# A change to a kernel

A Trainium2 kernel in raw Bass. Each change is traced through the code before it is run; then its result is given, and at the end why.

## The inputs

From the reference program:

~~~python
D_MODEL = 1024
BATCH = 1
SEQ = 128
DEPTH = 1
DEC_BATCH = 1
DEC_SEQ = 1024
PAST_LEN = 128
GRID_W = 64
POOL_GROUPS = 4
POOL_GROUP_DIM = D_MODEL // 8
POOL_DIM = POOL_GROUPS * POOL_GROUP_DIM
POOL_WINDOWS = (2, 4, 8, 16)
DN_HEADS = 8
DN_HEAD_DIM = D_MODEL // DN_HEADS
DN_DIM = DN_HEADS * DN_HEAD_DIM
CONV_K = 5
CHUNK = 64
N_BRANCH = 2
N_EXPERTS = 16
EXPERT_DIM = D_MODEL
EC_FACTOR = 2
EPS = 1e-6
OFF_POOL = 0
OFF_Q = OFF_POOL + POOL_DIM
OFF_K = OFF_Q + DN_DIM
OFF_V = OFF_K + DN_DIM
OFF_G = OFF_V + DN_DIM
OFF_BETA = OFF_G + DN_DIM
OFF_ALPHA = OFF_BETA + 2 * DN_HEADS
OFF_MERGE = OFF_ALPHA + 2 * DN_HEADS
IN_COLS = OFF_MERGE + N_BRANCH * D_MODEL
kernel_name = "hybrid_pool_deltanet_ec_diffusion_step"
_drawn_inputs = setup_inputs
def setup_inputs(seed: int = 0) -> dict:
    key = jax.random.key(seed)
    ks = jax.random.split(key, 26)
    f32 = jnp.float32
    def nrm(k, shape, scale):
        return jax.random.normal(k, shape, f32) * scale
    st_shape = (DEC_BATCH, DEPTH, DN_HEADS, DN_HEAD_DIM, DN_HEAD_DIM)
    a_log = jnp.log(jax.random.uniform(ks[10], (DEPTH, 2, DN_HEADS), f32, 1.0, 16.0))
    dt = jax.random.uniform(ks[11], (DEPTH, 2, DN_HEADS), f32, 1e-3, 1e-1)
    dt_bias = dt + jnp.log(-jnp.expm1(-dt))
    return {
        "x_prompt": nrm(ks[0], (BATCH, SEQ, D_MODEL), 1.0),
        "x_sample": nrm(ks[1], (DEC_BATCH, DEC_SEQ, D_MODEL), 1.0),
        "state_dn_fwd": nrm(ks[2], st_shape, 0.5),
        "state_dn_bwd": nrm(ks[3], st_shape, 0.5),
        "c": nrm(ks[4], (DEC_BATCH, D_MODEL), 1.0),
        "c_ctx": nrm(ks[5], (D_MODEL,), 1.0),
        "ada_w": nrm(ks[6], (DEPTH, D_MODEL, 6 * D_MODEL), 0.02),
        "ada_b": nrm(ks[7], (DEPTH, 6 * D_MODEL), 0.02),
        "norm1_g": 1.0 + nrm(ks[8], (DEPTH, D_MODEL), 0.05),
        "norm2_g": 1.0 + nrm(ks[9], (DEPTH, D_MODEL), 0.05),
        "w_in": nrm(ks[12], (DEPTH, D_MODEL, IN_COLS), D_MODEL ** -0.5),
        "pool_w": nrm(ks[13], (DEPTH, POOL_GROUPS, POOL_GROUP_DIM, POOL_GROUP_DIM), POOL_GROUP_DIM ** -0.5),
        "pool_scale": 1.0 + nrm(ks[14], (DEPTH, POOL_DIM), 0.1),
        "pool_proj": nrm(ks[15], (DEPTH, POOL_DIM, D_MODEL), POOL_DIM ** -0.5),
        "dn_conv": nrm(ks[16], (DEPTH, CONV_K, 3 * DN_DIM), CONV_K ** -0.5),
        "dn_a_log": a_log,
        "dn_dt_bias": dt_bias,
        "dn_onorm_g": 1.0 + nrm(ks[17], (DEPTH, DN_HEAD_DIM), 0.05),
        "dn_proj": nrm(ks[18], (DEPTH, DN_DIM, D_MODEL), DN_DIM ** -0.5),
        "w_out": nrm(ks[19], (DEPTH, D_MODEL, D_MODEL), D_MODEL ** -0.5),
        "router_w": nrm(ks[20], (DEPTH, D_MODEL, N_EXPERTS), D_MODEL ** -0.5),
        "exp_w_gate": nrm(ks[21], (DEPTH, N_EXPERTS, D_MODEL, EXPERT_DIM), D_MODEL ** -0.5),
        "exp_w_up": nrm(ks[22], (DEPTH, N_EXPERTS, D_MODEL, EXPERT_DIM), D_MODEL ** -0.5),
        "exp_w_down": nrm(ks[23], (DEPTH, N_EXPERTS, EXPERT_DIM, D_MODEL), EXPERT_DIM ** -0.5),
        "final_norm_g": 1.0 + nrm(ks[24], (D_MODEL,), 0.05),
    }
def setup_inputs(seed=0):
    import zlib
    import numpy as np
    out = dict(_drawn_inputs(seed))
    spreads = {}
    factors = {'state_dn_fwd': 6.441,
     'state_dn_bwd': 5.19,
     'norm2_g': 3.198,
     'pool_scale': 2.74,
     'dn_onorm_g': 7.294}
    for name, (base, spread) in spreads.items():
        noise = np.random.default_rng([zlib.crc32(name.encode()), seed]).standard_normal(out[name].shape)
        drawn = base * np.exp(spread * noise) if base else spread * noise
        out[name] = jnp.asarray(drawn.astype(out[name].dtype))
    for name, factor in factors.items():
        out[name] = (out[name] * factor).astype(out[name].dtype)
    return out
~~~

## The kernel

This version passes the check below. Parts that the changes do not touch are left out, as marked.

~~~python
from contextlib import ExitStack
import numpy as np
import concourse.bass as bass
from concourse import mybir
ALU = mybir.AluOpType
ACT = mybir.ActivationFunctionType
F32 = mybir.dt.float32
F16 = mybir.dt.float16
U32 = mybir.dt.uint32
AX_X = mybir.AxisListType.X
P = 128
D = 1024
KD = D // P
CTX, LAT = 128, 1024
T = CTX + LAT
NT = T // P
H = 8
NG = 4
WINDOWS = (2, 4, 8, 16)
GRID_W = 64
GRID_H = LAT // GRID_W
# ... lines 22 to 27 left out
OFF_POOL = 0
# ... lines 29 to 40 left out
ROW_ADA_B, ROW_NORM1, ROW_PSCALE, ROW_ONORM, ROW_CCTX, ROW_C = 0, 48, 56, 60, 61, 69
N_ROWS = 77
# ... lines 43 to 51 left out
def build(nc, a, out_p, out_s, out_sf, out_sb, dbg=None, stop=99):
    ctx = ExitStack()
    with ctx:
        sems = {}
        def sem(name):
            if name not in sems:
                sems[name] = ctx.enter_context(nc.semaphore(name))
            return sems[name]
        def reach(step):
            return sem(next(f"{e}_once" for e, steps in ONCE.items() if step in steps)), 1
        def at_step(step):
            e = next(e for e, steps in ONCE.items() if step in steps)
            return sem(f"{e}_once"), ONCE[e].index(step) + 1
        WORDS = (nc.sbuf_usable_end - nc.sbuf_base) // 4 - 64
        arena = ctx.enter_context(nc.sbuf_tensor("arena", [P, WORDS], F32))
        banks = [ctx.enter_context(nc.psum_tensor(f"bank{i}", [P, 512], F32)) for i in range(8)]
        at_word = [0]
        def take(n):
            o = at_word[0]
            at_word[0] += n
            assert at_word[0] <= WORDS, (at_word[0], WORDS)
            return arena[:, o:o + n]
        mod_dram = nc.dram_tensor("mod_dram", (2, 6 * D), F32).ap()
        b_dram = nc.dram_tensor("b_dram", (H * P, T), F32).ap()
        g_dram = nc.dram_tensor("g_dram", (2 * H, T), F32).ap()
        h2_dram = nc.dram_tensor("h2_dram", (T, D), F32).ap()
        x2_dram = nc.dram_tensor("x2_dram", (T, D), F32).ap()
# ... lines 79 to 82 left out
        cols = take(N_ROWS)
# ... lines 84 to 93 left out
        hT3 = hT.rearrange("p (k t) -> p k t", k=KD)
# ... lines 95 to 99 left out
        at_word[0] = BT_AT
        x_all = take(NT * D).rearrange("p (t d) -> p t d", t=NT)
        at_word[0] = HEADS_AT
# ... lines 103 to 116 left out
        def sync1(sp):
# ... lines 118 to 120 left out
            for src, row in ((ada_rows, ROW_ADA_B), (a["norm1_g"].rearrange("l (r p) -> (l r) p", p=P), ROW_NORM1),
# ... lines 122 to 125 left out
                sp.dma_start(rows_in[row:row + src.shape[0], :], src).then_inc(sem("consts_in"), 16)
            sp.dma_start(convr_in[0:CONV_ROWS, :], a["dn_conv"].rearrange("l t (j p) -> (l t j) p", p=P)).then_inc(sem("consts_in"), 16)
            sp.dma_start(mod_rows[0:2, :], a["ada_b"].to_broadcast([2, 6 * D])).then_inc(sem("adab_in"), 16)
# ... lines 129 to 169 left out
        def modulate_x(act):
            act.wait_ge(*at_step("modT_ready"))
            for j, (c, k, half_) in enumerate(H_USES):
                act.wait_ge(sem("xT_filled"), j + 1)
                n, at = (CTX, 0) if c == 0 else (512, CTX + 512 * half_)
                nc.scalar.activation(hT3[:, k, at:at + n], banks[2 + j % HB][:, 0:n], ACT.Identity,
                                     scale=amp3[:, c, k:k + 1], bias=modT3[:, c, k:k + 1]).then_inc(sem("hT_drained"), 1)
# ... lines 177 to 183 left out
        def sync3(sp):
            sp.dma_start(w_bd, a["w_in"][0].rearrange("(k p) n -> p k n", p=P)[:, :, OFF_BETA:OFF_MERGE]).then_inc(sem("bd_in"), 16)
            sp.dma_start(bias_rows, a["dn_dt_bias"].rearrange("l d h -> l (d h)").to_broadcast([P, 2 * H])).then_inc(sem("bd_in"), 16)
            sp.dma_start(alog_rows, a["dn_a_log"].rearrange("l d h -> l (d h)").to_broadcast([P, 2 * H])).then_inc(sem("bd_in"), 16)
# ... lines 188 to 229 left out
        def act1(act):
# ... lines 231 to 238 left out
            nc.scalar.activation(small[:, 20:20 + NT], small[:, 8:8 + NT], ACT.Sqrt, scale=1.0 / D, bias=eps_c).then_inc(*reach("x_std"))
# ... lines 240 to 245 left out
            nc.scalar.activation(tab["tmp2"], tab["tmp2"], ACT.Exp, scale=-1.0).then_inc(sem("act_order"), 1)
# ... lines 247 to 252 left out
        def dve1(dve):
# ... lines 254 to 269 left out
            for t in range(NT):
                nc.vector.tensor_scalar(x_all[:, t, :], x_all[:, t, :], small[:, 8 + t:9 + t], None, ALU.mult).then_inc(sem("xn_ready"), 1)
# ... lines 272 to 296 left out
            nc.vector.tensor_scalar(tab["g"], tab["g"], -1.0, None, ALU.mult).then_inc(*reach("g_ready"))
# ... lines 298 to 316 left out
        at_word[0] = BT_AT
        w_head = [take(KD * P).rearrange("p (k n) -> p k n", k=KD) for _ in range(4)]
# ... lines 319 to 333 left out
        S = [[take(P) for _ in range(2)] for _ in range(2)]
        scan = dm_flat[0][:, 0:6 * P].rearrange("p (s d c) -> p s d c", s=3, d=2)
        orow = small[:, 8:8 + NT]
        TRI = (banks[0:3], banks[3:6])
# ... lines 338 to 350 left out
        def drained_sem(d, name):
            return sem(f"drained{d}_{'dve' if (d, name) in BY_DVE else 'act'}")
# ... lines 353 to 364 left out
        SPAN = ((0, CTX), (CTX, 512), (CTX + 512, 512))
        UNITS = 12
        LEVELS_AT = 52
        MATS = (3, 0, 2, 1)
        LT_AT = 5 * KD + 4
        def unit_count(h, u):
            return UNITS * (h + 1) + u - 2
        def project(pe, h, i0, i1):
            for i in range(i0, i1):
                u, k = i // KD, i % KD
                at, n = SPAN[u % 3]
                m = MATS[u // 3]
                if k == 0:
                    if u % 3 == 0:
                        pe.wait_ge(sem(f"w_in{m}"), 16 * (h + 1 if m == 3 else h + 2))
                    if not (isinstance(h, int) and h == -1 and u < 5):
                        pe.wait_ge(sem("pj_drained"), unit_count(h, u) - 2)
                ins = nc.tensor.matmul(banks[6 + u % 2][:, 0:n], w_head[m][:, k, :], hT3[:, k, at:at + n], start=(k == 0), stop=(k == KD - 1))
                if k == KD - 1:
                    ins.then_inc(sem("pj_filled"), 1)
        SPANS_RAW = (PAD, LAT0 + PAD, LAT0 + PAD + 512)
        SPANS_CONV = (0, LAT0, LAT0 + 512)
        def evac_unit(act, h, u):
            n = SPAN[u % 3][1]
            act.wait_ge(sem("pj_filled"), unit_count(h, u))
            if u < 3:
                dst = gateT[:, SPANS_CONV[u]:SPANS_CONV[u] + n]
            else:
                at = SPANS_RAW[u % 3]
                dst = raw[MATS[u // 3]][:, at:at + n]
            nc.scalar.activation(dst, banks[6 + u % 2][:, 0:n], ACT.Copy).then_inc(sem("pj_drained"), 1)
        def load_w(sp, h, j):
            off = (OFF_Q, OFF_K, OFF_V, OFF_G)[j]
            sp.dma_start(w_head[j], a["w_in"][0].rearrange("(k p) n -> p k n", p=P)[:, :, bass.ds(off + h * P, P)]).then_inc(sem(f"w_in{j}"), 16)
        def load_decay_and_state(sp, h):
            for d in range(2):
                sp.dma_start(grow[d], g_dram[bass.ds(h + d * H, 1), :].to_broadcast([P, T])).then_inc(sem(f"grow_in{d}"), 16)
                sp.dma_start(S[d][1], (a["state_dn_fwd"], a["state_dn_bwd"])[d].rearrange("b l h k v -> (b l h k) v")[bass.ds(h * P, P), :]).then_inc(sem(f"S_in{d}"), 16)
        def store_states(sp, h):
            for d in range(2):
                sp.wait_ge(sem(f"S_upd{d}"), h * (NT + 1) + 2)
# ... lines 406 to 409 left out
        def sync4(sp):
            sp.wait_ge(sem("scan_done"), 1)
            sp.dma_start(small[0:1, 29:32], a["consts"][0][0:1, 0:3]).then_inc(sem("b_out"), 16)
            for j in range(4):
                load_w(sp, 0, j)
            load_decay_and_state(sp, 0)
            with sp.Fori(0, H - 1) as h:
                sp.wait_ge(sem("pj_filled"), unit_count(h - 1, UNITS - 1))
                for j in range(3):
                    load_w(sp, h + 1, j)
                sp.wait_ge(sem("pj_filled"), unit_count(h, 2))
                load_w(sp, h + 1, 3)
                store_states(sp, h)
# ... lines 423 to 430 stand in the diff
            pe.wait_ge(sem("scan_done"), h + 1)
            for d, name in enumerate(("nq", "nk")):
                pe.wait_ge(sem("sq_ready"), 2 * h + d + 1)
                for b, (at, n) in enumerate(SPAN):
                    nc.tensor.matmul(TRI[d][b][:, 0:n], ones, dm_flat[d][:, at:at + n], start=True, stop=True).then_inc(sem(f"filled{d}"), 1)
                fill(*((24, 32), (32, 40))[d])
            for d, name in ((1, "vT"), (0, "kT")):
                pe.wait_ge(sem("k_normed" if d == 0 else "v_ready"), h + 1)
                for g in range(3):
                    drained(pe, h, d, name, g)
                    for i in range(3):
                        last = nc.tensor.transpose(TRI[d][g][:, i * P:(i + 1) * P], (kT, vT)[d][:, tcol(3 * g + i):tcol(3 * g + i) + P], ident)
                    last.then_inc(sem(f"filled{d}"), 1)
            for d, name in enumerate(("kk", "kq")):
                if d == 1:
                    pe.wait_ge(sem("q_normed"), h + 1)
                for g in range(3):
                    drained(pe, h, d, name, g)
                    for i in range(3):
                        at = tcol(3 * g + i)
                        last = nc.tensor.matmul(TRI[d][g][:, i * P:(i + 1) * P], kT[:, at:at + P], (kT, qT)[d][:, at:at + P], start=True, stop=True)
                    last.then_inc(sem(f"filled{d}"), 1)
            fill(5 * KD, LT_AT)
            for d in range(2):
                for g in range(3):
                    pe.wait_ge(sem("lt_ready"), 6 * h + 3 * d + g + 1)
                    drained(pe, h, d, "LT", g)
                    for i in range(3):
                        last = nc.tensor.transpose(TRI[d][g][:, i * P:(i + 1) * P], Yf[d][:, 3 * g + i, :], ident)
                    last.then_inc(sem(f"filled{d}"), 1)
            def turn(d, name, src):
                for g in range(3):
                    drained(pe, h, d, name, g)
                    for i in range(3):
                        last = nc.tensor.transpose(TRI[d][g].bitcast(F16)[:, i * P:(i + 1) * P], src[d][:, 3 * g + i, :], ident_h)
                    last.then_inc(sem(f"filled{d}"), 1)
            def products(d, name, terms):
                for g in range(3):
                    drained(pe, h, d, name, g)
                    for i in range(3):
                        for n, (lhs, rhs) in enumerate(terms):
                            last = nc.tensor.matmul(TRI[d][g][:, i * P:(i + 1) * P], lhs if lhs.shape[1] == P else lhs[:, 3 * g + i, :],
# ... lines 473 to 479 left out
            for lv, b in enumerate(LEVELS):
# ... lines 481 to 501 left out
            for t in range(NT):
                for d in range(2):
                    s, ti = S[d][min(t, 1)], tile_at(d, t)
                    at = tcol(ti)
                    pe.wait_ge(sem(f"S_upd{d}"), h * (NT + 1) + t + 1)
                    if t == 1:
                        pe.wait_ge(sem(f"S_in{d}"), 16 * h + 16)
                    nc.tensor.matmul(TRI[d][0][:, 0:P], kT[:, at:at + P], s, start=True, stop=True).then_inc(sem(f"kS_filled{d}"), 1)
# ... lines 510 to 512 left out
                for d in range(2):
                    pe.wait_ge(sem(f"R_ready{d}"), h * NT + t + 1)
                    nc.tensor.matmul(TRI[d][1][:, 0:P], Yf[d][:, tile_at(d, t), :], scan[:, 0, d, :], start=True, stop=True).then_inc(sem(f"vn_filled{d}"), 1)
                if (t, 1) in scan_fills:
                    fill(slot, slot + 1)
                    slot += 1
                for d in range(2):
                    s, ti = S[d][min(t, 1)], tile_at(d, t)
                    pe.wait_ge(sem(f"vn_ready{d}"), h * NT + t + 1)
                    nc.tensor.matmul(TRI[d][0][:, 0:P], ktok[:, ti, :], scan[:, 2, d, :], start=True, stop=True)
                    if t > 0:
                        pe.wait_ge(sem(f"o_drained{d}"), h * NT + t)
                    nc.tensor.matmul(TRI[d][2][:, 0:P], grow[d][:, ti * P:(ti + 1) * P], s, start=True, stop=False)
                    nc.tensor.matmul(TRI[d][2][:, 0:P], attnT[d][:, ti, :], scan[:, 1, d, :], start=False, stop=True).then_inc(sem(f"o_filled{d}"), 1)
# ... lines 527 to 533 stand in the diff
                for i in range(3):
                    last = nc.tensor.transpose(TRI[0][g][:, i * P:(i + 1) * P], kq[0][:, 3 * g + i, :], ident)
                last.then_inc(sem("filled0"), 1)
        def flat(x, g):
            return x[:, 3 * g:3 * g + 3, :].rearrange("p t c -> p (t c)")
        def body_act(act, h, last_h=False):
            evac = (lambda u: None) if last_h else (lambda u: evac_unit(act, h, u))
            def silu(j):
                if j < 3:
                    act.wait_ge(sem("conv_done"), 3 * h + MATS.index(j))
                else:
                    act.wait_ge(sem("pj_drained"), unit_count(h, 2))
                for n, at in ((CTX, 0), (LAT, LAT0)):
                    last = nc.scalar.activation(qkvg[j][:, at:at + n], qkvg[j][:, at:at + n], ACT.Silu)
# ... lines 548 to 551 left out
                else:
                    last.then_inc(sem("qk_silu"), 1)
                    act.wait_ge(sem("qk_silu"), 2 * h + j + 1)
                    nc.scalar.activation(dm_flat[j][:, 0:CTX], qkvg[j][:, 0:CTX], ACT.Square)
                    nc.scalar.activation(dm_flat[j][:, CTX:T], qkvg[j][:, LAT0:LAT0 + LAT], ACT.Square).then_inc(sem("sq_ready"), 1)
            silu(0)
            silu(2)
            act.wait_ge(sem("scan_done"), h + 1)
# ... lines 560 to 565 left out
            for d in range(2):
                for b, (at, n) in enumerate(SPAN):
                    filled(act, h, d, ("nq", "nk")[d], b)
                    nc.scalar.activation(dm_flat[d][:, at:at + n], TRI[d][b][:, 0:n], ACT.Ln, bias=eps_c).then_inc(sem(f"drained{d}_act"), 1)
            for d in (1, 0):
                all_drained(act, h, d, ("nq", "nk")[d])
                nc.scalar.activation(dm_flat[d], dm_flat[d], ACT.Exp, scale=-0.5, bias=qscale_c if d == 0 else 0.0).then_inc(sem("rnorm"), 1)
            evac(4)
            for g in range(3):
                filled(act, h, 0, "kT", g)
                nc.scalar.activation(flat(ktok, g), TRI[0][g][:, 0:384], ACT.Copy).then_inc(sem("drained0_act"), 1)
            act.wait_ge(sem("b_out"), 16 * h + 16)
            for d in range(2):
                for g in range(3):
                    filled(act, h, d, ("kk", "kq")[d], g)
                    nc.scalar.activation(kq_flat[d][:, g * 384:(g + 1) * 384], TRI[d][g][:, 0:384], ACT.Copy).then_inc(sem(f"drained{d}_act"), 1)
# ... lines 582 to 586 left out
            for d in range(2):
                for g in range(3):
                    act.wait_ge(sem("nl_masked"), 6 * h + 3 * d + g + 1)
                    nc.scalar.activation(flat(nL[d], g), flat(Yf[d], g), ACT.Copy).then_inc(sem("nL_ready"), 1)
            evac(5)
            def copy(d, name, dst, dt=F32):
                for g in range(3):
                    filled(act, h, d, name, g)
                    src = TRI[d][g] if dt == F32 else TRI[d][g].bitcast(dt)
                    nc.scalar.activation(flat(dst[d], g), src[:, 0:384], ACT.Copy).then_inc(sem(f"drained{d}_act"), 1)
# ... lines 597 to 606 left out
            for t in range(NT):
                for d in range(2):
# ... lines 609 to 611 left out
                    nc.scalar.activation(scan[:, 1, d, :], TRI[d][1][:, 0:P], ACT.Copy).then_inc(sem(f"vn_ready{d}"), 1)
                for d in range(2):
                    act.wait_ge(sem(f"o_filled{d}"), h * NT + t + 1)
                    nc.scalar.activation(kq[d][:, tile_at(d, t), :], TRI[d][2][:, 0:P], ACT.Copy).then_inc(sem(f"o_drained{d}"), 1)
# ... lines 616 to 618 left out
            nc.scalar.activation(orow, orow, ACT.Ln, scale=1.0 / P, bias=eps_c).then_inc(sem("o_ln"), 1)
            act.wait_ge(sem("o_ln"), h + 1)
            nc.scalar.activation(orow, orow, ACT.Exp, scale=-0.5).then_inc(sem("o_rstd"), 1)
        def conv_tap(dve, h, j, tap):
            if tap == 0:
                dve.wait_ge(sem("pj_drained"), unit_count(h - 1, 3 * MATS.index(j) + 2))
            else:
                dve.wait_ge(sem("tap_done"), h * (3 * (TAPS - 1)) + (MATS.index(j) - 1) * (TAPS - 1) + tap)
# ... lines 627 to 632 left out
        def body_dve(dve, h, last_h=False):
            for tap in range(TAPS):
                conv_tap(dve, h, 1, tap)
            for d, name in ((1, "k_normed"), (0, "q_normed")):
                dve.wait_ge(sem("rnorm"), 2 * h + 2 - d)
                nc.vector.tensor_tensor(qkvg[d][:, 0:CTX], qkvg[d][:, 0:CTX], dm_flat[d][:, 0:CTX], ALU.mult)
                nc.vector.tensor_tensor(qkvg[d][:, LAT0:LAT0 + LAT], qkvg[d][:, LAT0:LAT0 + LAT], dm_flat[d][:, CTX:T], ALU.mult).then_inc(sem(name), 1)
            for g in range(3):
                filled(dve, h, 1, "vT", g)
                nc.vector.tensor_copy(flat(vtok, g), TRI[1][g][:, 0:384]).then_inc(sem("drained1_dve"), 1)
# ... lines 643 to 649 left out
            for d in range(2):
                dve.wait_ge(sem("decay_masked"), 2 * h + d + 1)
                all_drained(dve, h, 0, "kk")
                for g in range(3):
                    nc.vector.tensor_tensor(Yf[d][:, 3 * g:3 * g + 3, :], kq[0][:, 3 * g:3 * g + 3, :], dm[d][:, 3 * g:3 * g + 3, :], ALU.mult).then_inc(sem("lt_ready"), 1)
            for d in range(2):
                nc.vector.tensor_copy(Xs[d], ident_h.unsqueeze(1).to_broadcast([P, NT, P])).then_inc(sem("X_eye"), 1)
            for d in range(2):
                for g in range(3):
                    filled(dve, h, d, "LT", g)
                    nc.vector.tensor_tensor(Yf[d][:, 3 * g:3 * g + 3, :], TRI[d][g][:, 0:384].rearrange("p (t c) -> p t c", t=3),
                                            tab["nbeta"][:, 3 * g:3 * g + 3, bass.ds(h + d * H, 1)].to_broadcast([P, 3, P]), ALU.mult).then_inc(sem(f"drained{d}_dve"), 1)
            for d in range(2):
                dve.wait_ge(sem("grow_exp"), 2 * h + d + 1)
                nc.vector.tensor_tensor(grow[d][:, 0:CTX], qT[:, 0:CTX], grow[d][:, 0:CTX], ALU.mult)
                nc.vector.tensor_tensor(grow[d][:, CTX:T], qT[:, LAT0:LAT0 + LAT], grow[d][:, CTX:T], ALU.mult).then_inc(sem("qd_ready"), 1)
            dve.wait_ge(sem("X_eye"), 2 * h + 2)
            for d in range(2):
                for g in range(3):
                    dve.wait_ge(sem("nL_ready"), 6 * h + 3 * d + g + 1)
                    alone(dve)
                    nc.vector.copy_predicated(Xs[d][:, 3 * g:3 * g + 3, :], masks[:, d, 0, :].unsqueeze(1).to_broadcast([P, 3, P]), nL[d][:, 3 * g:3 * g + 3, :]).then_inc(sem("X_init"), 1)
            def copy1(name):
                for g in range(3):
                    filled(dve, h, 1, name, g)
                    nc.vector.tensor_copy(flat(Zs[1], g), TRI[1][g][:, 0:384]).then_inc(sem("drained1_dve"), 1)
            for lv, b in enumerate(LEVELS):
                copy1(f"Z{b}")
                for d in range(2):
                    for g in range(3):
                        filled(dve, h, d, f"P{b}", g)
                        alone(dve)
                        nc.vector.copy_predicated(Ys[d][:, 3 * g:3 * g + 3, :], masks[:, 1 - d, lv + 1, :].unsqueeze(1).to_broadcast([P, 3, P]),
                                                  TRI[d][g][:, 0:384].rearrange("p (t c) -> p t c", t=3)).then_inc(sem(f"drained{d}_dve"), 1)
            copy1("res")
            for d in range(2):
                for g in range(3):
                    filled(dve, h, d, "fix", g)
                    nc.vector.tensor_tensor(flat(Yf[d], g), TRI[d][g][:, 0:384], flat(Ys[d], g), ALU.add).then_inc(sem(f"drained{d}_dve"), 1)
            for d in range(2):
                dve.wait_ge(sem("vb_ready"), 2 * h + d + 1)
            for t in range(NT):
                for d in range(2):
                    ti = tile_at(d, t)
                    dve.wait_ge(sem(f"kS_filled{d}"), h * NT + t + 1)
                    nc.vector.scalar_tensor_tensor(scan[:, 0, d, :], TRI[d][0][:, 0:P], tab["nbeg"][:, ti, bass.ds(h + d * H, 1)],
                                                   vb[d][:, ti, :], ALU.mult, ALU.add).then_inc(sem(f"R_ready{d}"), 1)
                if not last_h:
                    conv_tap(dve, h + 1, 2 * (t // TAPS), t % TAPS)
                for d in range(2):
# ... lines 700 to 702 left out
                    nc.vector.scalar_tensor_tensor(s, s, tab["dl"][:, ti, bass.ds(h + d * H, 1)], TRI[d][0][:, 0:P], ALU.mult, ALU.add).then_inc(sem(f"S_upd{d}"), 1)
# ... lines 704 to 708 left out
            nc.vector.tensor_tensor(kq[0], kq[0], orow.unsqueeze(2).to_broadcast([P, NT, P]), ALU.mult).then_inc(sem("o_normed"), 1)
            on = cols[:, ROW_ONORM:ROW_ONORM + 1]
            dve.wait_ge(sem("gate_ready"), h + 1)
            for g in range(3):
                filled(dve, h, 0, "oT", g)
                if g == 0:
                    nc.vector.scalar_tensor_tensor(kq_flat[1][:, 0:P], TRI[0][0][:, 0:P], on, gateT[:, 0:P], ALU.mult, ALU.mult)
                    nc.vector.scalar_tensor_tensor(kq_flat[1][:, P:3 * P], TRI[0][0][:, P:3 * P], on, gateT[:, LAT0:LAT0 + 2 * P], ALU.mult, ALU.mult).then_inc(sem("drained0_dve"), 1)
                else:
                    at = tcol(3 * g)
                    nc.vector.scalar_tensor_tensor(kq_flat[1][:, 3 * g * P:(3 * g + 3) * P], TRI[0][g][:, 0:3 * P], on, gateT[:, at:at + 3 * P], ALU.mult, ALU.mult).then_inc(sem("drained0_dve"), 1)
            nc.vector.memset(small[:, 5:6], 0.0).then_inc(sem("b_ready"), 1)
            nc.vector.memset(small[:, 3:4], 0.0).then_inc(sem("scan_done"), 1)
            for d in range(2):
                dve.wait_ge(sem(f"S_out{d}"), 16 * h + 16)
                nc.vector.memset(S[d][0], 0.0).then_inc(sem(f"S_upd{d}"), 1)
        def dve4_first(dve):
# ... lines 726 to 733 left out
            nc.vector.memset(small[:, 3:4], 0.0).then_inc(sem("scan_done"), 1)
            dve.wait_ge(sem("scan_done"), 1)
            for d in range(2):
                nc.vector.memset(S[d][0], 0.0).then_inc(sem(f"S_upd{d}"), 1)
        def body_pool(pool, h):
# ... lines 739 to 750 left out
            for d in range(2):
                pool.wait_ge(sem("decay_masked"), 2 * h + d + 1)
                all_drained(pool, h, 1, "kq")
                nc.gpsimd.tensor_tensor(attnT[d], kq[1], dm[d], ALU.mult).then_inc(sem("attn_ready"), 1)
# ... lines 755 to 757 left out
            for d in range(2):
                all_drained(pool, h, 1, "vT")
                nc.gpsimd.tensor_tensor(vb[d], vtok, tab["beta"][:, :, bass.ds(h + d * H, 1)].to_broadcast([P, NT, P]), ALU.mult).then_inc(sem("vb_ready"), 1)
# ... lines 761 to 764 left out
            nc.gpsimd.tensor_tensor(kq[1], kq[0], kq[0], ALU.mult).then_inc(sem("o_squared"), 1)
        def prologue_pe(pe):
            pe.wait_ge(sem("scan_done"), 1)
            project(pe, -1, 3 * KD, 12 * KD)
            project(pe, 0, 0, 2 * KD)
        def prologue_act(act):
            act.wait_ge(sem("scan_done"), 1)
# ... lines 772 to 776 left out
        def _(sp):
# ... lines 778 to 783 left out
        def _(pe):
# ... lines 785 to 793 left out
        def _(act):
# ... lines 795 to 802 left out
        def _(dve):
# ... lines 804 to 815 left out
        def _(pool):
            if stop >= 4:
                with pool.Fori(0, H) as h:
                    body_pool(pool, h)
            from_later["gpsimd"](pool)
def later(nc, a, v, out_p, out_s, dbg, stop):
    alone, reach, at_step = v["alone"], v["reach"], v["at_step"]
    sem, take, at_word, banks, arena = v["sem"], v["take"], v["at_word"], v["banks"], v["arena"]
    ident, cols, modT3, small, eps_c = v["ident"], v["cols"], v["modT3"], v["small"], v["eps_c"]
    hT3, bT = v["hT3"], v["bT"]
    bT3 = bT.rearrange("p (k t) -> p k t", k=KD)
    HEADS_AT, BT_AT, PERSIST = v["HEADS_AT"], v["BT_AT"], v["PERSIST"]
    mod_dram, h2_dram, x2_dram = v["mod_dram"], v["h2_dram"], v["x2_dram"]
    w_in3 = a["w_in"][0].rearrange("(k p) n -> p k n", p=P)
    COLS = ((0, CTX), (CTX, 512), (CTX + 512, 512))
# ... lines 831 to 837 stand in the diff
    HALO = WINDOWS[-1] // 2
    GWP, GHP = GRID_W + 2 * HALO, GRID_H + 2 * HALO
    colbuf = [take(GRID_H * GWP).rearrange("p (r c) -> p r c", r=GRID_H) for _ in range(3)]
# ... lines 841 to 882 stand in the diff
            act.wait_ge(sem("u_filled"), g + 1)
# ... lines 884 to 893 stand in the diff
        p4_out(NG - 1)
    def dve5(dve):
        n = [0]
        def step(ins):
            n[0] += 1
            ins.then_inc(sem("dve_pool"), 1)
            dve.wait_ge(sem("dve_pool"), n[0])
        nc.vector.memset(colbuf[0], 0.0)
        nc.vector.memset(rowbuf[0], 0.0)
        nc.vector.memset(ctxbuf[0], 0.0).then_inc(*reach("halo_zero"))
        for g, w in enumerate(WINDOWS):
            dve.wait_ge(sem("u_drained"), g + 1)
            m = w.bit_length() - 1
            src, width = colbuf[0], GWP
            for s in range(m):
                sh = 1 << s
                width -= sh
                if s == m - 1:
                    f = HALO - w // 2
                    step(nc.vector.tensor_tensor(rowbuf[0][:, HALO:HALO + GRID_H, :], src[:, :, f:f + GRID_W], src[:, :, f + sh:f + sh + GRID_W], ALU.add))
                else:
                    dst = colbuf[1 + s % 2]
                    step(nc.vector.tensor_tensor(dst[:, :, 0:width], src[:, :, 0:width], src[:, :, sh:sh + width], ALU.add))
                    src = dst
            src, rows = rowbuf[0], GHP
            for s in range(m):
                sh = 1 << s
                rows -= sh
                if s == m - 1:
                    f = HALO - w // 2
                    if g > 0:
                        dve.wait_ge(sem("p4_filled"), g)
                    step(nc.vector.tensor_tensor(mean[:, CTX:T].rearrange("p (r c) -> p r c", c=GRID_W), src[:, f:f + GRID_H, :], src[:, f + sh:f + sh + GRID_H, :], ALU.add))
                else:
                    dst = rowbuf[1 + s % 2]
                    step(nc.vector.tensor_tensor(dst[:, 0:rows, :], src[:, 0:rows, :], src[:, sh:sh + rows, :], ALU.add))
                    src = dst
            src, width = ctxbuf[0], CTX + 2 * HALO
            for s in range(m):
                sh = 1 << s
                width -= sh
                if s == m - 1:
                    f = HALO - w // 2
                    step(nc.vector.tensor_tensor(mean[:, 0:CTX], src[:, f:f + CTX], src[:, f + sh:f + sh + CTX], ALU.add))
                else:
                    dst = ctxbuf[1 + s % 2]
                    step(nc.vector.tensor_tensor(dst[:, 0:width], src[:, 0:width], src[:, sh:sh + width], ALU.add))
                    src = dst
            dve.wait_ge(sem("inv_in"), 16 * (g + 1))
            step(nc.vector.tensor_tensor(mean, mean, inv, ALU.mult))
            nc.vector.tensor_tensor(mean, mean, u, ALU.subtract).then_inc(sem("pool_in_ready"), 1)
    at_word[0] = MIX_AT
    mixT = take(KD * T)
# ... lines 947 to 952 stand in the diff
    sg_all = v["mask_words"][:, 0:4 * CH].rearrange("p (s b c) -> p s b c", s=2, b=2)
    sg = [[sg_all[:, i, j, :] for j in range(2)] for i in range(2)]
    BR = ((0, KD), (KD, 2 * KD), (2 * KD, 2 * KD + NG), (2 * KD + NG, KB))
    def load_mix(sp, dt, s):
        for k0, src, col in ((0, w_in3, OFF_MERGE), (KD, w_in3, OFF_MERGE + D),
                             (2 * KD, a["pool_proj"][0].rearrange("(k p) n -> p k n", p=P), 0),
                             (2 * KD + NG, a["dn_proj"][0].rearrange("(k p) n -> p k n", p=P), 0)):
# ... lines 960 to 968 stand in the diff
                load_mix(sp, i * 2 + 2 + s, s)
# ... lines 970 to 976 stand in the diff
                pe.wait_ge(sem(f"w_mix_in{s}"), 64 * i + 64)
                for c in range(NTC):
                    n = s * NTC + c
# ... lines 980 to 985 stand in the diff
    def act6(act):
        with act.Fori(0, KD // 2) as i:
            for n in range(2 * NTC):
                st = n % 2
                act.wait_ge(sem("mix_filled"), i * (2 * NTC) + n + 1)
                act.wait_ge(sem("mix_drained"), i * (2 * NTC) + n + 1)
                for br in range(2):
                    last = nc.scalar.activation(sg[st][br], banks[4 * st + br][:, 0:CH], ACT.Sigmoid)
                last.then_inc(sem("gates_ready"), 1)
    def dve6(dve):
        dve.wait_ge(sem("p4_drained"), NG)
        dve.sem_inc(sem("mix_drained"), 2)
        with dve.Fori(0, KD // 2) as i:
            for n in range(2 * NTC):
                st, s, c = n % 2, n // NTC, n % NTC
                dve.wait_ge(sem("gates_ready"), i * (2 * NTC) + n + 1)
                for br in range(2):
                    nc.vector.tensor_tensor(sg[st][br], sg[st][br], banks[4 * st + 2 + br][:, 0:CH], ALU.mult).then_inc(sem("mix_prod"), 1)
                dve.wait_ge(sem("mix_prod"), i * (4 * NTC) + 2 * n + 2)
                nc.vector.tensor_tensor(mixT[:, bass.ds((i * 2 + s) * T + c * CH, CH)], sg[st][0], sg[st][1], ALU.add).then_inc(sem("mix_drained"), 1)
    at_word[0] = PERSIST
    row = {n: [take(D) for _ in range(2)] for n in ("gate1", "amp2", "shift2")}
    norm2_row = take(D)
    router = take(KD * E).rearrange("p (k e) -> p k e", k=KD)
    assert at_word[0] <= BT_AT
    at_word[0] = BT_AT
    XR = 2
    x_t = [take(D) for _ in range(XR)]
    h2_t = [take(D) for _ in range(XR)]
    prod = [take(D) for _ in range(XR)]
    h2T = [take(D).rearrange("p (k t) -> p k t", k=KD) for _ in range(XR)]
    assert at_word[0] <= HEADS_AT
# ... lines 1018 to 1024 left out
    def sync7(sp):
        sp.wait_ge(sem("mix_drained"), MIX_ALL)
        for c in range(2):
            for i, n in ((2, "gate1"), (4, "amp2"), (3, "shift2")):
                sp.dma_start(row[n][c], mod_dram[c:c + 1, i * D:(i + 1) * D].to_broadcast([P, D])).then_inc(sem("rows_in"), 16)
        sp.dma_start(norm2_row, a["norm2_g"].to_broadcast([P, D])).then_inc(sem("rows_in"), 16)
# ... lines 1031 to 1033 left out
        for t in range(NT):
            sp.wait_ge(sem("x1_ready"), t + 1)
            sp.dma_start(x2_dram[t * P:(t + 1) * P, :], x_t[t % XR]).then_inc(sem(f"x1_out{t % XR}"), 16)
# ... lines 1037 to 1041 left out
    def pe7(pe):
        pe.wait_ge(sem("w_out_in"), 16)
        pe.wait_ge(sem("mix_drained"), MIX_ALL)
        def project(t):
            if t >= 2:
                pe.wait_ge(sem("y_drained"), t - 1)
            for half in range(2):
                for k in range(KD):
                    last = nc.tensor.matmul(banks[2 * (t % 2) + half][:, 0:512], mixT3[:, k, t * P:(t + 1) * P], w_outs[:, k, half * 512:(half + 1) * 512], start=(k == 0), stop=(k == KD - 1))
            last.then_inc(sem("y_filled"), 1)
# ... lines 1052 to 1066 left out
    def act7(act):
        for t in range(NT):
            act.wait_ge(sem("x1_ready"), t + 1)
            nc.scalar.activation(prod[t % XR], x_t[t % XR], ACT.Square, accum_out=ssum[t % 2]).then_inc(sem("act7"), 1)
            act.wait_ge(sem("act7"), 2 * t + 1)
            nc.scalar.activation(lnb[t % 2], ssum[t % 2], ACT.Ln, scale=1.0 / D, bias=eps_c).then_inc(sem("act7"), 1)
            act.wait_ge(sem("act7"), 2 * t + 2)
            nc.scalar.activation(rstd[t % 2], lnb[t % 2], ACT.Exp, scale=-0.5).then_inc(sem("rstd2"), 1)
# ... lines 1075 to 1078 left out
    def dve7(dve):
# ... lines 1080 to 1084 left out
        for t in range(NT):
# ... lines 1086 to 1099 left out
            nc.vector.scalar_tensor_tensor(h2_t[s], x_t[s], rstd[t % 2], row["amp2"][c], ALU.mult, ALU.mult).then_inc(sem("h2_scaled"), 1)
            dve.wait_ge(sem("h2_scaled"), t + 1)
            nc.vector.tensor_tensor(h2_t[s], h2_t[s], row["shift2"][c], ALU.add).then_inc(sem("h2_ready"), 1)
    at_word[0] = PERSIST
# ... lines 1104 to 1113 left out
    def dve8(dve):
# ... lines 1115 to 1122 left out
        nc.vector.tensor_tensor(lg3, lps, mx.unsqueeze(2).to_broadcast([P, NT, E]), ALU.subtract).then_inc(*reach("route_shift"))
# ... lines 1124 to 1126 left out
        nc.vector.tensor_tensor(af3, af3, sm.unsqueeze(2).to_broadcast([P, NT, E]), ALU.mult).then_inc(*reach("aff_ready"))
# ... lines 1128 to 1131 left out
        for at, n_tok, cap, col in ((CTX, LAT, CAP_L, 0), (0, CTX, CAP_C, CAP_L)):
# ... lines 1133 to 1140 left out
        nc.vector.tensor_scalar(idxf[0:E, 0:CAP_L], idxf[0:E, 0:CAP_L], float(CTX), None, ALU.add).then_inc(*reach("topk_ready"))
# ... lines 1142 to 1160 left out
    HALF = D // 2
# ... lines 1162 to 1169 left out
    def load_unit(sp, e, u_):
        m, half = WMATS[u_]
        src = a[("exp_w_gate", "exp_w_up", "exp_w_down")[m]][0].rearrange("e k n -> (e k) n")[bass.ds(e * D, D), half * HALF:(half + 1) * HALF]
        sp.dma_start(w_unit[u_], src.rearrange("(k p) n -> p k n", p=P)).then_inc(sem(f"unit_in{u_}"), 16)
# ... lines 1174 to 1192 left out
    def scatter(pool, e):
        pool.wait_ge(sem("ys_ready"), e + 1)
        alone(pool)
        nc.gpsimd.indirect_dma_start(x2_dram, bass.IndirectOffsetOnAxis(ap=idx_now[1][:, 0:1], axis=0), ys_l, None, compute_op=ALU.add).then_inc(sem("scattered"), 16)
        nc.gpsimd.indirect_dma_start(x2_dram, bass.IndirectOffsetOnAxis(ap=idx_now[1][0:CAP_C, 1:2], axis=0), ys_c[0:CAP_C, :], None, compute_op=ALU.add).then_inc(sem("scattered"), 16)
# ... lines 1198 to 1262 left out
    def evac_in(act, e):
        act.wait_ge(sem("xsT_filled"), e + 1)
        for b, nk in ((0, 3), (1, 3), (2, 2)):
            last = nc.scalar.activation(xsT[:, 3 * b:3 * b + nk, :].rearrange("p k c -> p (k c)"), banks[b][:, 0:nk * CAP], ACT.Copy)
        last.then_inc(sem("xsT_ready"), 1)
    def body9_act(act, e, last_e=False):
# ... lines 1269 to 1273 left out
        for dt in range(KD):
            act.wait_ge(sem("dn_filled"), e * KD + dt + 1)
            nc.scalar.activation(ysT[:, dt, 0:CAP_L], banks[5 + dt % 2][:, 0:CAP_L], ACT.Copy, scale=modT3[:, 1, 5 * KD + dt:5 * KD + dt + 1])
            nc.scalar.activation(ysT[:, dt, CAP_L:CAP], banks[5 + dt % 2][:, CAP_L:CAP], ACT.Copy, scale=modT3[:, 0, 5 * KD + dt:5 * KD + dt + 1]).then_inc(sem("dn_drained"), 1)
# ... lines 1278 to 1286 left out
    def weigh(dve, e):
# ... lines 1288 to 1291 left out
        for half in range(2):
            nc.vector.tensor_scalar(ys_l[:, half * 512:(half + 1) * 512], banks[half][:, 0:512], gates_l[:, bass.ds(e, 1)], None, ALU.mult)
        for half in range(2):
            last = nc.vector.tensor_scalar(ys_c[0:CAP_C, half * 512:(half + 1) * 512], banks[(2, 7)[half]][0:CAP_C, 0:512], gates_c[0:CAP_C, bass.ds(e, 1)], None, ALU.mult)
        last.then_inc(sem("ys_ready"), 1)
        nc.vector.memset(small[:, 4:5], 0.0).then_inc(sem("ysT_drained"), 1)
    def body9_dve(dve, e, first=False, last_e=False):
# ... lines 1299 to 1301 left out
        for f in range(KD):
            dve.wait_ge(sem("sil_ready"), e * KD + f + 1)
            nc.vector.tensor_tensor(hid[:, f, :], sil[f % 2], banks[3 + f % 2][:, CAP:2 * CAP], ALU.mult).then_inc(sem("gu_drained"), 1)
            if f == 2 and not first:
                weigh(dve, e - 1)
    def dve9(dve):
        for name, k in (("gu_drained", 2), ("dn_drained", 2)):
            dve.sem_inc(sem(name), k)
        dve.wait_ge(*at_step("routes_ready"))
        set_gather_idx(0)
        body9_dve(dve, 0, first=True)
        with dve.Fori(1, E - 1) as e:
            body9_dve(dve, e)
        body9_dve(dve, E - 1, last_e=True)
# ... lines 1316 to 1336 stand in the diff
            sp.wait_ge(sem(f"S_out{d}"), 16 * H)
    def store_y(sp, t):
        dst = out_p[0] if t == 0 else out_s[0, (t - 1) * P:t * P, :]
        sp.wait_ge(sem("yf_ready"), t + 1)
# ... lines 1341 to 1348 stand in the diff
            nc.scalar.activation(frs[:, t:t + 1], fln[:, t:t + 1], ACT.Exp, scale=-0.5).then_inc(sem("frs_ready"), 1)
    def dve10(dve):
        dve.wait_ge(sem("fin_in"), 16)
        for t in range(NT):
# ... lines 1353 to 1359 stand in the diff
        if stop >= 6:
            sync6(sp)
            sync7(sp)
        if stop >= 9:
            sync9(sp)
            sync10(sp)
    def f_pe(pe):
        if stop >= 5:
            pe5(pe)
        if stop >= 6:
            pe6(pe)
            pe7(pe)
        if stop >= 8:
# ... lines 1373 to 1375 left out
    def f_act(act):
# ... lines 1377 to 1383 left out
        if stop >= 9:
            act9(act)
            act10(act)
# ... lines 1387 to 1401 left out
_INS = ["x_prompt", "x_sample", "state_dn_fwd", "state_dn_bwd", "c", "c_ctx", "ada_w", "ada_b", "norm1_g",
        "norm2_g", "w_in", "pool_w", "pool_scale", "pool_proj", "dn_conv", "dn_a_log", "dn_dt_bias",
        "dn_onorm_g", "dn_proj", "w_out", "router_w", "exp_w_gate", "exp_w_up", "exp_w_down", "final_norm_g"]
_OUTS = [(1, CTX, D), (1, LAT, D), (1, 1, H, P, P), (1, 1, H, P, P)]
def shape_constants():
# ... lines 1407 to 1410 left out
    for lv in range(7):
        b = 1 << lv
        masks[0, lv] = (r // b % 2 == 1) & (c // b == r // b - 1)
        masks[1, lv] = masks[0, lv].T
    inv = np.zeros((NG, T), np.float32)
# ... lines 1416 to 1418 left out
    for g, w in enumerate(WINDOWS):
        inv[g, :CTX] = 1.0 / counts(CTX, w)
        inv[g, CTX:] = (1.0 / (counts(GRID_H, w)[:, None] * counts(GRID_W, w)[None, :])).ravel()
# ... lines 1422 to 1435 left out
~~~

## The check

Each version is built for the chip and then run in the instruction-level simulator with its race detector on. The run must end, and the outputs must be finite and agree with the reference within bounds. A version can fail by a data race, a semaphore race, a deadlock, NaN or inf, wrong values, a read of memory that it has not written, or a refusal by the build. The simulator fills memory that was never written with NaN and refuses most reads of bytes that still belong to an earlier tile.

## Change 1, to the kernel above

~~~diff
--- before.py
+++ after.py
@@ -423,8 +423,20 @@
                 store_b(sp, h)
                 sp.wait_ge(sem("scan_done"), h + 2)
                 load_decay_and_state(sp, h + 1)
+            sp.wait_ge(sem("pj_filled"), unit_count(H - 1, 2))
+            for g in range(NG):
+                sp.dma_start(w_head[g], a["w_in"][0].rearrange("(k p) n -> p k n", p=P)[:, :, OFF_POOL + g * P:OFF_POOL + (g + 1) * P]).then_inc(sem("w_pool_in"), 16)
             store_states(sp, H - 1)
             store_b(sp, H - 1)
+        def project_pool(pe, g):
+            if g > 0:
+                pe.wait_ge(sem("u_drained"), g)
+            else:
+                pe.wait_ge(sem("w_pool_in"), 16 * NG)
+            for b, (at, n) in enumerate(SPAN):
+                for k in range(KD):
+                    last = nc.tensor.matmul(TRI[1][b][:, 0:n], w_head[g][:, k, :], hT3[:, k, at:at + n], start=(k == 0), stop=(k == KD - 1))
+            last.then_inc(sem("u_filled"), 1)
         def body_pe(pe, h, last_h=False):
             fill = (lambda *x: None) if last_h else (lambda i0, i1: project(pe, h, i0, i1))
             project(pe, h, 2 * KD, 3 * KD)
@@ -527,7 +539,11 @@
                 if (t, 2) in scan_fills:
                     fill(slot, slot + 1)
                     slot += 1
-            if not last_h:
+            if last_h:
+                pe.wait_ge(sem("o_drained1"), H * NT)
+                pe.wait_ge(sem("S_upd1"), H * (NT + 1))
+                project_pool(pe, 0)
+            else:
                 project(pe, h + 1, 0, 2 * KD)
             pe.wait_ge(sem("o_normed"), h + 1)
             for g in range(3):
@@ -831,7 +847,6 @@
     at_word[0] = HEADS_AT
     p4 = take(NG * T).rearrange("p (g t) -> p g t", g=NG)
     MIX_AT = at_word[0]
-    w_pool = take(KD * NG * P).rearrange("p (k n) -> p k n", k=KD)
     pool_w = take(NG * P).rearrange("p (g n) -> p g n", g=NG)
     inv = take(T)
     u = take(T)
@@ -841,42 +856,39 @@
     rowbuf = [take(GHP * GRID_W).rearrange("p (r c) -> p r c", r=GHP) for _ in range(3)]
     ctxbuf = [take(CTX + 2 * HALO) for _ in range(3)]
     mean = take(T)
+    POOL_END = at_word[0]
     def sync5(sp):
         sp.wait_ge(sem("scan_done"), H + 1)
         sp.wait_ge(sem("b_out"), 16 * H + 16)
+        sp.dma_start(pool_w, a["pool_w"][0].rearrange("g c n -> c g n")).then_inc(sem("pool_w_in"), 16)
+        sp.dma_start(inv, a["inv_count"][0:1, :].to_broadcast([P, T])).then_inc(sem("inv_in"), 16)
+        for d in range(2):
+            sp.wait_ge(sem(f"S_upd{d}"), H * (NT + 1) + 1)
+        for s in range(2):
+            load_mix(sp, s, s)
+        for g in range(1, NG):
+            sp.wait_ge(sem("pool_in_ready"), g)
+            sp.dma_start(inv, a["inv_count"][g:g + 1, :].to_broadcast([P, T])).then_inc(sem("inv_in"), 16)
+        sp.wait_ge(sem("u_filled"), NG)
         sp.dma_start(bT3, v["b_dram"].rearrange("(k p) t -> p k t", p=P)).then_inc(sem("b_in"), 16)
-        for src, dst in ((w_in3[:, :, OFF_POOL:OFF_POOL + NG * P], w_pool), (a["pool_w"][0].rearrange("g c n -> c g n"), pool_w)):
-            sp.dma_start(dst, src).then_inc(sem("pool_w_in"), 16)
-        for g in range(NG):
-            if g > 0:
-                sp.wait_ge(sem("pool_in_ready"), g)
-            sp.dma_start(inv, a["inv_count"][g:g + 1, :].to_broadcast([P, T])).then_inc(sem("inv_in"), 16)
     def pe5(pe):
-        pe.wait_ge(sem("pool_w_in"), 32)
-        def project(g):
-            if g > 0:
-                pe.wait_ge(sem("u_drained"), g)
-            else:
-                pe.wait_ge(sem("scan_done"), H + 1)
-            for b, (at, n) in enumerate(COLS):
-                for k in range(KD):
-                    last = nc.tensor.matmul(banks[b][:, 0:n], w_pool[:, k, g * P:(g + 1) * P], hT3[:, k, at:at + n], start=(k == 0), stop=(k == KD - 1))
-            last.then_inc(sem("u_filled"), 1)
-        project(0)
         for g in range(NG):
             if g + 1 < NG:
-                project(g + 1)
+                v["project_pool"](pe, g + 1)
+            if g == 0:
+                pe.wait_ge(sem("pool_w_in"), 16)
+                pe.wait_ge(sem("scan_done"), H + 1)
+            else:
+                pe.wait_ge(sem("p4_drained"), g)
             pe.wait_ge(sem("pool_in_ready"), g + 1)
-            if g > 0:
-                pe.wait_ge(sem("p4_drained"), g)
             for b, (at, n) in enumerate(COLS):
-                last = nc.tensor.matmul(banks[3 + b][:, 0:n], pool_w[:, g, :], mean[:, at:at + n], start=True, stop=True)
+                last = nc.tensor.matmul(banks[b][:, 0:n], pool_w[:, g, :], mean[:, at:at + n], start=True, stop=True)
             last.then_inc(sem("p4_filled"), 1)
     def act5(act):
         def p4_out(g):
             act.wait_ge(sem("p4_filled"), g + 1)
             for b, (at, n) in enumerate(COLS):
-                last = nc.scalar.activation(p4[:, g, at:at + n], banks[3 + b][:, 0:n], ACT.Copy, scale=cols[:, ROW_PSCALE + g:ROW_PSCALE + g + 1])
+                last = nc.scalar.activation(p4[:, g, at:at + n], banks[b][:, 0:n], ACT.Copy, scale=cols[:, ROW_PSCALE + g:ROW_PSCALE + g + 1])
             last.then_inc(sem("p4_drained"), 1)
         act.wait_ge(*at_step("halo_zero"))
         for g in range(NG):
@@ -884,10 +896,10 @@
             if g > 0:
                 act.wait_ge(sem("pool_in_ready"), g)
             for b, (at, n) in enumerate(COLS):
-                nc.scalar.activation(u[:, at:at + n], banks[b][:, 0:n], ACT.Copy)
-            nc.scalar.activation(ctxbuf[0][:, HALO:HALO + CTX], banks[0][:, 0:CTX], ACT.Copy)
+                nc.scalar.activation(u[:, at:at + n], banks[3 + b][:, 0:n], ACT.Copy)
+            nc.scalar.activation(ctxbuf[0][:, HALO:HALO + CTX], banks[3][:, 0:CTX], ACT.Copy)
             for b in range(2):
-                last = nc.scalar.activation(colbuf[0][:, 8 * b:8 * b + 8, HALO:HALO + GRID_W], banks[1 + b][:, 0:512].rearrange("p (r c) -> p r c", c=GRID_W), ACT.Copy)
+                last = nc.scalar.activation(colbuf[0][:, 8 * b:8 * b + 8, HALO:HALO + GRID_W], banks[4 + b][:, 0:512].rearrange("p (r c) -> p r c", c=GRID_W), ACT.Copy)
             last.then_inc(sem("u_drained"), 1)
             if g > 0:
                 p4_out(g - 1)
@@ -947,6 +959,7 @@
     mixT3 = mixT.rearrange("p (k t) -> p k t", k=KD)
     w_outs = take(KD * D).rearrange("p (k n) -> p k n", k=KD)
     KB = 2 * KD + NG + KD
+    assert at_word[0] >= POOL_END
     w_mix = [take(KB * P).rearrange("p (k n) -> p k n", k=KB) for _ in range(2)]
     NTC = 3
     CH = T // NTC
@@ -960,9 +973,6 @@
             nk = NG if k0 == 2 * KD else KD
             sp.dma_start(w_mix[s][:, k0:k0 + nk, :], src[:, :, bass.ds(dt * P + col, P)]).then_inc(sem(f"w_mix_in{s}"), 16)
     def sync6(sp):
-        sp.wait_ge(sem("p4_drained"), NG)
-        for s in range(2):
-            load_mix(sp, s, s)
         with sp.Fori(0, KD // 2 - 1) as i:
             for s in range(2):
                 sp.wait_ge(sem("mix_filled"), i * (2 * NTC) + (s + 1) * NTC)
@@ -970,7 +980,6 @@
         sp.dma_start(w_outs, a["w_out"][0].rearrange("(k p) n -> p k n", p=P)).then_inc(sem("w_out_in"), 16)
     def pe6(pe):
         srcs = (hT3, hT3, p4, bT3)
-        pe.wait_ge(sem("b_in"), 16)
         pe.wait_ge(sem("p4_drained"), NG)
         with pe.Fori(0, KD // 2) as i:
             for s in range(2):
@@ -980,6 +989,8 @@
                     st = n % 2
                     pe.wait_ge(sem("mix_drained"), i * (2 * NTC) + n + 1)
                     for br, (k0, k1) in enumerate(BR):
+                        if br == 3:
+                            pe.wait_ge(sem("b_in"), 16)
                         for k in range(k0, k1):
                             last = nc.tensor.matmul(banks[4 * st + br][:, 0:CH], w_mix[s][:, k, :], srcs[br][:, k - k0, c * CH:(c + 1) * CH], start=(k == k0), stop=(k == k1 - 1))
                     last.then_inc(sem("mix_filled"), 1)
@@ -1316,21 +1327,18 @@
         weigh(dve, E - 1)
     at_word[0] = ROUTE_END
     fin_row = take(D)
-    xf = [take(D) for _ in range(3)]
+    xf_all = take(NT * D).rearrange("p (t d) -> p t d", t=NT)
+    XF_GROUPS = ((0, 1), (1, 4), (4, NT))
     yf = [take(D) for _ in range(3)]
     sqf = take(D)
     fss, fln, frs = take(NT), take(NT), take(NT)
     def sync10(sp):
         sp.wait_ge(sem("scattered"), 32 * E)
         sp.dma_start(fin_row, a["final_norm_g"].rearrange("(o d) -> o d", o=1).to_broadcast([P, D])).then_inc(sem("fin_in"), 16)
+        for g, (t0, t1) in enumerate(XF_GROUPS):
+            sp.dma_start(xf_all[:, t0:t1, :], x2_dram[t0 * P:t1 * P, :].rearrange("(t p) d -> p t d", p=P)).then_inc(sem(f"xf_in{g}"), 16)
         for t in range(NT):
-            if t >= 3:
-                sp.wait_ge(sem("yf_ready"), t - 2)
-            sp.dma_start(xf[t % 3], x2_dram[t * P:(t + 1) * P, :]).then_inc(sem(f"xf_in{t % 3}"), 16)
-            if t >= 2:
-                store_y(sp, t - 2)
-        store_y(sp, NT - 2)
-        store_y(sp, NT - 1)
+            store_y(sp, t)
         for s in range(3):
             sp.wait_ge(sem(f"y_out{s}"), 16 * 3)
         for d in range(2):
@@ -1341,8 +1349,8 @@
         sp.dma_start(dst, yf[t % 3]).then_inc(sem(f"y_out{t % 3}"), 16)
     def act10(act):
         for t in range(NT):
-            act.wait_ge(sem(f"xf_in{t % 3}"), 16 * (t // 3 + 1))
-            nc.scalar.activation(sqf, xf[t % 3], ACT.Square, accum_out=fss[:, t:t + 1]).then_inc(sem("act10"), 1)
+            act.wait_ge(sem(f"xf_in{[t < t1 for _, t1 in XF_GROUPS].index(True)}"), 16)
+            nc.scalar.activation(sqf, xf_all[:, t, :], ACT.Square, accum_out=fss[:, t:t + 1]).then_inc(sem("act10"), 1)
             act.wait_ge(sem("act10"), 2 * t + 1)
             nc.scalar.activation(fln[:, t:t + 1], fss[:, t:t + 1], ACT.Ln, scale=1.0 / D, bias=eps_c).then_inc(sem("act10"), 1)
             act.wait_ge(sem("act10"), 2 * t + 2)
@@ -1353,7 +1361,7 @@
             dve.wait_ge(sem("frs_ready"), t + 1)
             if t >= 3:
                 dve.wait_ge(sem(f"y_out{t % 3}"), 16 * (t // 3))
-            nc.vector.scalar_tensor_tensor(yf[t % 3], xf[t % 3], frs[:, t:t + 1], fin_row, ALU.mult, ALU.mult).then_inc(sem("yf_ready"), 1)
+            nc.vector.scalar_tensor_tensor(yf[t % 3], xf_all[:, t, :], frs[:, t:t + 1], fin_row, ALU.mult, ALU.mult).then_inc(sem("yf_ready"), 1)
     def f_sync(sp):
         if stop >= 5:
             sync5(sp)
~~~

### Trace

1. The diff, hunk by hunk.
- `sync4`: four loads of pool columns into `w_head[0..3]`, semaphore `w_pool_in`.
- New `project_pool`: reads `w_head`, `hT3`; writes `TRI[1]` (banks 3 to 5); increments `u_filled`.
- `body_pe`, last head: two waits, then `project_pool(pe, 0)`.
- `later`: `w_pool` removed, so `pool_w`, `inv`, `u`, `colbuf`, `rowbuf`, `ctxbuf`, `mean` move down 4096 words. `POOL_END` is recorded.
- `sync5`/`pe5`/`act5`: reordered loads, first `load_mix` moved here, `b_in` last; u banks and p4 banks swapped.
- `sync6`, `pe6`: waits removed, the `b_in` wait placed at `br == 3`; an assert on `POOL_END`.
- Phase 10: `xf` ring replaced by `xf_all` with three group loads.

2. Are the `w_head` loads early? `unit_count(7,2)` = 12*8+2-2 = 96. Filled units: head -1 u=3 gives 1, u=11 gives 9; head 0 u=0,1,2 give 10, 11, 12. Head 7's u=2 is therefore 96, the last projection, since `fill` is empty when `last_h` holds. Every stationary read from `w_head` precedes that increment; the Trainium skill says matmuls complete in program order. `sp.wait_ge(sem("pj_filled"), 96)` covers all four slots.

3. Does PE see all four loads? `w_pool_in` reaches 64 only when all four have landed, and the g=0 call waits `16 * NG` = 64. The shared semaphore is read only at its full total, so no partial count matters. Shapes: lhsT [128,128], rhs [128,128 or 512], one bank per span.

4. Are banks 3 to 5 free at the early call? Bank 3 holds kS and the state product, read by DVE before `S_upd1`. That semaphore counts 1 from `dve4_first`, then NT+1 = 10 per head; before the last memset it is 1+70+9 = 80 = H*(NT+1). The wait is exact. Bank 4 (`vn`) was drained before `vn_ready1`, which PE waited on. Bank 5 is covered by `o_drained1` >= 72 = 8*9. After it, PE transposes `kq[0]` into `TRI[0]`, different banks.

5. Later projections and p4. Program order on PE: project 1, p4 0, project 2, p4 1, project 3, p4 2, p4 3. Project 1 waits `u_drained` 1; ACT gives it after `halo_zero` and `u_filled` 1. p4 0 writes banks 0 to 2, last read by DVE for `oT`; `scan_done` >= 9 (1 + 8 heads) follows those reads. p4 1 waits `p4_drained` 1. ACT at g=1 waits `u_filled` 2 and `pool_in_ready` 1, drains, then runs `p4_out(0)`. PE project 2 waits `u_drained` 2, already available then. p4 3 needs `p4_drained` 3, given by `p4_out(2)` at g=3. No cycle.

6. `sync5`. `inv` for g=1..3 waits `pool_in_ready` g, after the multiply by `inv` finished, so one load is in flight at a time and `16*(g+1)` stays exact. `u_filled` 4 then releases the `bT3` load, which overlies `w_head`; all project_pool reads are done by then. Loads of `w_mix` and `b_in` do not wait on anything behind them on SP.

7. `load_mix` before the pool ends: does `w_mix` overlap pool buffers? Offsets from HEADS_AT in words: p4 to 4608, `pool_w` to 5120, `inv` to 6272, `u` to 7424, `colbuf` 3*1280 to 11264, `rowbuf` 3*2048 to 17408, `ctxbuf` 3*144 to 17840, `mean` to 18992. `mixT` 4608 to 13824, `w_outs` to 22016, so the assert holds and `w_mix` starts at 22016. Head buffers there: `scan_done` 9 and `b_out` 144 are waited, and DVE's last memsets of `S` by `S_upd` >= 81 = 1+80.

8. `w_outs` overlies pool buffers but its load follows `mix_filled`, which PE reaches only after `p4_drained` 4. `mixT` writes follow `p4_drained` 4 in `dve6`. In `pe6`, `b_in` is awaited before the first `bT3` read; banks 4 to 7 are drained since `p4_drained` 4 follows `u_drained` 4.

9. Does anything still read the moved buffers' bytes? Before, `u_filled` 1 came after the `pool_w_in` loads and so after `b_out`. Now ACT's writes of `u`, `colbuf[0]`, `ctxbuf[0]` need only `halo_zero` and `u_filled`, and DVE's first pool steps follow. The store of the last head's `b`, evidently from `kq_flat[1]`, may be in flight: DVE waits `S_out`, not `b_out`, before the memsets in what is printed. If `kq[1]` lies in `u`, `colbuf[0]`, `ctxbuf[0]` or in what DVE writes before its first `inv_in` wait, that would be a race. Its placement is in the lines left out (319 to 333), as are lines 804 to 815 of the DVE queue. The memsets in the passing code also ran without a printed `b_out` wait, at offsets 11520 to 12800, 15360 to 17408 and 21504 to 21648, which narrows the placement but does not settle it. The suspicion stays open and unproved.

10. Other head buffers in those bytes: PE's transposes of `kq[0]`, ACT's `o_rstd`, and Pool's `o_squared` all feed DVE instructions before `scan_done`. DVE's `halo_zero` follows, so ACT's writes are ordered behind them.

11. Phase 10. `xf_all` adds 6144 words above `ROUTE_END`; that total cannot be formed from the printed lines. Loads wait `scattered` 32*E, which follows the last expert's work. Groups: t=0 in 0, t=1..3 in 1, t=4..8 in 2; each has its own semaphore and a wait of 16. DVE reads `xf_all` after `frs_ready`, itself behind ACT's wait. `store_y` runs t=0..8; DVE at t=3 waits `y_out0` 16, stored at t=0. `y_out{s}` ends at 48 each. `x2_dram` viewed as "p t d" keeps partition as dim 0 on the SBUF side.

12. Weighing: every count tested is exact, and no printed line gives a failure. The riskiest new access is the early `u`/`colbuf` writing against the last `b` store, whose overlap hangs on an unprinted layout. The early `project_pool(0)` into banks 3 to 5 is closed by `pe.wait_ge(sem("S_upd1"), H * (NT + 1))` and the `o_drained1` wait. The forecast is a pass, with a data race as the main alternative.

Verdict before the run: it passes the check (chance of passing: 66 in 100).

### Result

The version passed the check.

## Why change 1 passed

A near version failed with a data race:

~~~text
RaceCondition: Single-core race (core 0)
WRITE(arena) without proper synchronization with prior op WRITE(arena) which is DVE instruction #1450, but this WRITE is only synchronized with DVE instructions through #1449. The current op is SDMA packets on HWDGE queue of SP (qSPDynamicHW) engines 0,1,2,3,4,5,6,7,8,9,10,11,12,13,14,15 (#136 on engine 0).
Prior Instruction I-7343 : DVE Memset wait:S[S_out0]>=128 out=[dt.float32@arena_set+47405:[[53157, 128], [1, 128]]] mode=Const constant=0  update:S[S_upd0]++1
[cut]
~~~

From that version to this one:

~~~diff
--- before.py
+++ after.py
@@ -863,4 +863,6 @@
         sp.dma_start(pool_w, a["pool_w"][0].rearrange("g c n -> c g n")).then_inc(sem("pool_w_in"), 16)
         sp.dma_start(inv, a["inv_count"][0:1, :].to_broadcast([P, T])).then_inc(sem("inv_in"), 16)
+        for d in range(2):
+            sp.wait_ge(sem(f"S_upd{d}"), H * (NT + 1) + 1)
         for s in range(2):
             load_mix(sp, s, s)
~~~

The easiest place to break is the first `load_mix(sp, s, s)`, now issued from `sync5` before the pooling branch has finished. `w_mix` reuses arena bytes of the head phase, and DVE's last writes there come after its last `scan_done` increment: `nc.vector.memset(S[d][0], 0.0).then_inc(sem(f"S_upd{d}"), 1)`. So `scan_done` at H + 1 = 9 does not cover them.

The line that does is `sp.wait_ge(sem(f"S_upd{d}"), H * (NT + 1) + 1)`. Each `S_upd` gets 1 from `dve4_first` and 9 + 1 = 10 per head, so 81 is reached only by the last memset.

The near version lacks just this loop. Its message names an SP DMA write against DVE #1450, a Memset at `arena_set+47405` with `wait:S[S_out0]>=128` (16 * 7 + 16, the last head) and `S_upd0++1`. SP was ordered only through #1449, likely the `scan_done` memset. The DMA is likely a `w_mix` load.

The deciding rule comes from the code and the message: a semaphore covers only what precedes its increment. The Trainium skill's PSUM page adds that an increment attached to an engine instruction fires on its completion. The kernel before the change loaded `w_mix` only after `p4_drained` reached `NG`, which lies behind later DVE work.

On a chip. No chip run of this version is shown, and a pass in the simulator leaves that open.

The trace in hindsight. Step 7 decided it: it found that `w_mix` lies over head buffers and closed the last memsets of `S` with 81 = 1 + 80, the wait that the near version lacks. Step 5 is false in "`u_drained` 2, already available then": ACT starts that drain only after `pool_in_ready` 1, the same event that releases PE's first p4 product, so PE may have to block; no cycle follows. The other numbers recount correctly.

Step 9 rested on the left-out placement of `kq[1]`, and step 7 on the unprinted place of `S`. The pass shows that the simulator found no race with the last store of `b`; the wait on `S_out0` and the increment of `S_upd0` in the message name `S[0][0]`. Step 11 left the space total open, and the build accepted it.

To carry over. When a DMA prefetch into reused memory is moved earlier, list the last read and the last write of those bytes by each engine and each DMA, and check that the awaited counts include them, not merely a phase-end increment issued before them.
